# A change to a kernel

A Trainium2 kernel in raw Bass for eight cores. Each change is traced through the code before it is run; then its result is given, and at the end why.

## The inputs

From the reference program:

~~~python
D_MODEL = 1024
BATCH = 2
SEQ = 8192
DEPTH = 2
N_META = 16
CONV_WIDTH = 3
N_HEADS = 16
HEAD_DIM = 64
N_KV_HEADS = 4
Q_PER_KV = N_HEADS // N_KV_HEADS
WINDOW = 128
BLOCK = 128
ROPE_THETA = 10000.0
N_GROUPS = 4
EXPERTS_PER_GROUP = 8
N_EXPERTS = N_GROUPS * EXPERTS_PER_GROUP
TOP_K = 2
D_EXPERT = 256
N_A_LAYERS = DEPTH // 2
N_B_LAYERS = DEPTH - N_A_LAYERS
NORM_EPS = 1e-5
NEG_INF = -1e30
kernel_name = "yoco_shortconv_swa_sink_hier_moe"
def setup_inputs(seed: int = 0) -> dict:
    key = jax.random.key(seed)
    ks = jax.random.split(key, 21)
    D, F, E, G = D_MODEL, D_EXPERT, N_EXPERTS, N_GROUPS
    nrm = lambda k, s, sc: jax.random.normal(k, s, jnp.float32) * sc
    gain = lambda k, s: 1.0 + 0.02 * jax.random.normal(k, s, jnp.float32)
    return {
        "x": nrm(ks[0], (BATCH, SEQ, D), 1.0),
        "meta_tokens": nrm(ks[1], (N_META, D), 1.0),
        "conv_norm_g": gain(ks[2], (N_A_LAYERS, D)),
        "conv_w_in": nrm(ks[3], (N_A_LAYERS, D, 3 * D), D ** -0.5),
        "conv_w": nrm(ks[4], (N_A_LAYERS, CONV_WIDTH, D), CONV_WIDTH ** -0.5),
        "conv_w_out": nrm(ks[5], (N_A_LAYERS, D, D), D ** -0.5),
        "kv_norm_g": gain(ks[6], (D,)),
        "w_kv": nrm(ks[7], (D, 2 * N_KV_HEADS * HEAD_DIM), D ** -0.5),
        "attn_norm_g": gain(ks[8], (N_B_LAYERS, D)),
        "w_q": nrm(ks[9], (N_B_LAYERS, D, N_HEADS * HEAD_DIM), D ** -0.5),
        "w_o": nrm(ks[10], (N_B_LAYERS, N_HEADS * HEAD_DIM, D), (N_HEADS * HEAD_DIM) ** -0.5),
        "sinks": nrm(ks[11], (N_B_LAYERS, N_HEADS), 0.5),
        "ffn_norm_g": gain(ks[12], (DEPTH, D)),
        "router_group_w": nrm(ks[13], (DEPTH, D, G), D ** -0.5),
        "router_group_b": nrm(ks[14], (DEPTH, G), 0.01),
        "router_expert_w": nrm(ks[15], (DEPTH, D, E), D ** -0.5),
        "router_expert_b": nrm(ks[16], (DEPTH, E), 0.01),
        "w_gate": nrm(ks[17], (DEPTH, E, D, F), D ** -0.5),
        "w_up": nrm(ks[18], (DEPTH, E, D, F), D ** -0.5),
        "w_down": nrm(ks[19], (DEPTH, E, F, D), F ** -0.5),
        "final_norm_g": gain(ks[20], (D,)),
    }
~~~

## The kernel

This version passes the check below. Parts that the changes do not touch are left out, as marked.

~~~python
import numpy as np
from contextlib import ExitStack
import concourse.bass as bass
import concourse.mybir as mybir
from concourse.bass_utils import run_bass_kernel_spmd
F32 = mybir.dt.float32
BF16 = mybir.dt.bfloat16
ALU = mybir.AluOpType
AF = mybir.ActivationFunctionType
AX = mybir.AxisListType
I32 = mybir.dt.int32
U16 = mybir.dt.uint16
D = 1024
NCH = 8
# ... lines 15 to 21 left out
NE = 32
# ... lines 23 to 41 left out
NOV = [n_overflow(TT - 2), n_overflow(OWN)]
ALONE = 2
CONV_TILES = [(0, 130)] + [(HALO + TW * k, TW) for k in range(OWN // TW)]
# ... lines 45 to 51 left out
    def wait_ge(self, sem, n):
        n += self.start.get(sem.name, 0) if n > 0 else 0
        if n > self.seen.get(sem.name, 0):
            self.seen[sem.name] = n
            self.eng.wait_ge(sem, n)
SOFT = {"x", "win", "wout", "zero", "sc", "cp", "w", "xo", "wo", "yo", "wk", "wv", "ya", "yb", "cs", "tab", "wq", "woa", "fy"}
COPIED = [list(range(3, NE, 2)), list(range(NE))]
def build_program():
# ... lines 60 to 87 left out
    with ExitStack() as es:
        made, spare, start = {}, [], {}
        def S(name):
            if name not in made:
                fresh = name.rstrip("0123456789") in SOFT or not spare
                made[name] = es.enter_context(nc.semaphore(name)) if fresh else spare.pop()
            return made[name]
# ... lines 95 to 120 left out
        ps = es.enter_context(nc.psum_tensor("psb", [128, 4096], F32))
# ... lines 122 to 131 left out
        arena = sb(es, "arena", [128, 4, 6144], BF16)
        flat = arena[:, :, :].rearrange("p a b -> p (a b)")
# ... lines 134 to 152 left out
        SEQS = []
        for l in range(2):
            seq, done = [], 0
            for e in range(NE):
                seq.append(("m", e))
                late, of = e - ALONE + 2, NE - ALONE
                want = (late * NOV[l] + of - 1) // of if late > 0 else 0
                while done < min(want, NOV[l]):
                    seq.append(("o", done))
                    done += 1
            SEQS.append(seq)
# ... lines 164 to 185 left out
        def go(l, j):
            return j + NOV[0] * l
        nbar = [0]
        def barrier(waits, table=None):
# ... lines 190 to 195 left out
            if table is not None:
                overflow_dve(table)
# ... lines 198 to 202 left out
        def SS_pe(sq, bank, n, lo, hi):
            for c in range(lo, hi):
                mm = nc.tensor.matmul(ph(bank, 0, n), lhsT=onesb[:], rhs=sq[:, c, :n], start=(c == 0), stop=(c == NCH - 1))
            return mm
# ... lines 207 to 266 left out
        def dispatch_pe(l, d, i, B):
# ... lines 268 to 277 left out
            elif i == g["route"]:
# ... lines 279 to 281 left out
                for b in range(nb):
                    for c in range(NCH):
                        pe.wait_ge(S("x32"), 8 * D_ + c + 1)
                        mm = nc.tensor.matmul(ps[:, 3584 + 64 * b:3584 + 64 * b + 36], lhsT=B["x32"][:, c, 128 * b:128 * b + 128], rhs=B["wr"][:, c, :],
                                              start=(c == 0), stop=(c == NCH - 1))
                mm.then_inc(S("logits"), 1)
# ... lines 288 to 293 left out
            elif i == g["place"]:
# ... lines 295 to 301 left out
                for b in range(nb):
                    mm = nc.tensor.matmul(ps[:, base + 64:base + 96], lhsT=ones1[:], rhs=B["selb"][:, b, :], start=(b == 0), stop=(b == nb - 1))
                mm.then_inc(S("place"), 1)
        def rows_pe(l, d, b, B):
            pe.wait_ge(S("xnb"), 2 * tile_id(l, d) + 2)
            pv = ps[:, 3584:4096].bitcast(BF16)
            for c in range(NCH):
                mm = nc.tensor.transpose(out=pv[:, c * 128:(c + 1) * 128], in_=B["xnb"][:, c, 128 * b:128 * b + 128], identity=identb[:])
            mm.then_inc(S("rowsT"), 1)
# ... lines 311 to 371 left out
                V(nc.vector.scalar_tensor_tensor(out=T("den"), in0=T("dv"), scalar=1.0, in1=T("gsum"), op0=ALU.add, op1=ALU.mult))
                V(nc.vector.reciprocal(out=slotw[l][:, blk0:blk0 + nb, 0:1], in_=T("den")))
                nc.vector.tensor_tensor(out=slotw[l][:, blk0:blk0 + nb, 1:2], in0=slotw[l][:, blk0:blk0 + nb, 0:1], in1=T("dv"),
                                        op=ALU.mult).then_inc(S("slotw"), 1)
            elif i == g["send"]:
                dve.wait_ge(S("pick"), D_ + 1)
                V(nc.vector.tensor_reduce(out=B["sf"][:, 0:nb, :], in_=B["pick"][:, 0:nb, :, :], axis=AX.X, op=ALU.add))
                nc.vector.tensor_copy(out=slot[l][:, blk0:blk0 + nb, :], in_=B["sf"][:, 0:nb, :]).then_inc(S("slot"), 1)
        nrp = [0]
        def dispatch_pool(l, d, i, B):
            nb, D_ = TILES[l][d][1] // 128, tile_id(l, d)
            T = lambda k: B[k][:, 0:nb, :]
            row = lambda ap, w: ap.unsqueeze(1).to_broadcast([128, nb, w])
            def P(ins):
                nrp[0] += 1
                ins.then_inc(S("rp"), 1)
                pool.wait_ge(S("rp"), nrp[0])
            if i == STAGE[l]["slots"]:
                pool.wait_ge(S("cnt"), D_ + 1)
                pool.wait_ge(S("slot"), D_)
                P(nc.gpsimd.tensor_tensor(out=T("tt"), in0=T("pos"), in1=row(c_turn, 32), op=ALU.mult))
                P(nc.gpsimd.tensor_tensor(out=T("tt"), in0=T("tt"), in1=row(c_delta, 32), op=ALU.add))
                P(nc.gpsimd.tensor_scalar(out=T("val"), in0=T("pos"), scalar1=float(CAP), scalar2=None, op0=ALU.is_ge))
                P(nc.gpsimd.tensor_tensor(out=T("tt"), in0=T("tt"), in1=T("val"), op=ALU.mult))
                P(nc.gpsimd.tensor_tensor(out=T("tt"), in0=T("tt"), in1=T("pos"), op=ALU.add))
                P(nc.gpsimd.tensor_scalar(out=T("val"), in0=T("pos"), scalar1=128.0, scalar2=None, op0=ALU.is_ge))
                P(nc.gpsimd.tensor_tensor(out=T("val"), in0=T("val"), in1=row(c_rest, 32), op=ALU.mult))
                P(nc.gpsimd.tensor_tensor(out=T("tt"), in0=T("tt"), in1=T("val"), op=ALU.add))
                P(nc.gpsimd.tensor_tensor(out=T("val"), in0=T("tt"), in1=row(c_base, 32), op=ALU.add))
                nc.gpsimd.tensor_tensor(out=B["pick"][:, 0:nb, :, :], in0=B["sel"][:, 0:nb, :, :],
                                        in1=T("val").unsqueeze(2).to_broadcast([128, nb, 2, 32]), op=ALU.mult).then_inc(S("pick"), 1)
            if i != STAGE[l]["send"]:
                return
            for b in range(nb):
                bb = blk_id(l, d) + b
                q = bb % 2
                pool.wait_ge(S("slot"), tile_id(l, d) + 1)
                pool.wait_ge(S("xr"), bb + 1)
                if l == 0 and bb == 0:
                    pool.wait_ge(S("zero"), 16)
                for k in range(2):
                    scatter(xs[:], slot[l][:, blk_of(l, d) + b, k:k + 1], B["xr"][q][:].bitcast(U16), NSLOT - 1).then_inc(S("sc%d" % q), 16)
        def overflow_dve(l):
            J = NOV[l]
            room = arena[:, 3, :].bitcast(F32)
            le, lc = room[:, 800:800 + 32 * J], room[:, 800 + 32 * J:800 + 64 * J]
            O, at = {}, 512
            for k, n in (("nov", 32), ("cum", 32), ("ej", J), ("cp", J), ("bj", J), ("cn", J), ("ri", J), ("iv", J)):
                O[k] = room[:, at:at + n]
                at += n
            O["g"] = room[:, 0:512].rearrange("p (e x) -> p e x", e=32)
            le = le.rearrange("p (j x) -> p j x", j=J)
            lc = lc.rearrange("p (j x) -> p j x", j=J)
            jr = c_j[:, 0:J]
            def V(ins):
                nrv[0] += 1
                ins.then_inc(S("rv"), 1)
                dve.wait_ge(S("rv"), nrv[0])
            jx = lambda ap: ap.unsqueeze(2).to_broadcast([128, J, 32])
            xj = lambda ap: ap.unsqueeze(1).to_broadcast([128, J, 32])
            V(nc.vector.tensor_tensor(out=O["g"], in0=cnt[l][:].unsqueeze(2).to_broadcast([128, 32, 16]),
                                      in1=c_thr.unsqueeze(1).to_broadcast([128, 32, 16]), op=ALU.is_gt))
            V(nc.vector.tensor_reduce(out=O["nov"], in_=O["g"], axis=AX.X, op=ALU.add))
            V(nc.vector.tensor_tensor_scan(out=O["cum"], data0=c_one32, data1=O["nov"], initial=0.0, op0=ALU.mult, op1=ALU.add))
            V(nc.vector.tensor_tensor(out=le, in0=xj(O["cum"]), in1=jx(jr), op=ALU.is_le))
            V(nc.vector.tensor_reduce(out=O["ej"], in_=le, axis=AX.X, op=ALU.add))
            V(nc.vector.tensor_tensor(out=lc, in0=le, in1=xj(O["cum"]), op=ALU.mult))
            V(nc.vector.tensor_reduce(out=O["cp"], in_=lc, axis=AX.X, op=ALU.max))
            V(nc.vector.tensor_tensor(out=O["bj"], in0=jr, in1=O["cp"], op=ALU.subtract))
            V(nc.vector.tensor_tensor(out=le, in0=xj(c_i32), in1=jx(O["ej"]), op=ALU.is_equal))
            V(nc.vector.tensor_tensor(out=lc, in0=le, in1=xj(cnt[l][:]), op=ALU.mult))
            V(nc.vector.tensor_reduce(out=O["cn"], in_=lc, axis=AX.X, op=ALU.add))
            V(nc.vector.tensor_scalar(out=O["ri"], in0=O["bj"], scalar1=128.0, scalar2=c_p, op0=ALU.mult, op1=ALU.add))
            V(nc.vector.scalar_tensor_tensor(out=O["iv"], in0=O["cn"], scalar=-float(CAP), in1=O["ri"], op0=ALU.add, op1=ALU.is_le))
            V(nc.vector.tensor_scalar(out=O["iv"], in0=O["iv"], scalar1=float(1 << 20), scalar2=float(32 * CAP), op0=ALU.mult, op1=ALU.add))
            V(nc.vector.scalar_tensor_tensor(out=O["iv"], in0=O["ej"], scalar=float(OVROWS), in1=O["iv"], op0=ALU.mult, op1=ALU.add))
            V(nc.vector.tensor_tensor(out=O["iv"], in0=O["iv"], in1=O["ri"], op=ALU.add))
            V(nc.vector.tensor_scalar(out=O["ri"], in0=O["ri"], scalar1=-2.0, scalar2=float(-15 * OVROWS - 1), op0=ALU.mult, op1=ALU.add))
            V(nc.vector.scalar_tensor_tensor(out=O["ri"], in0=O["ej"], scalar=16.0, in1=O["ri"], op0=ALU.is_ge, op1=ALU.mult))
            V(nc.vector.tensor_tensor(out=O["iv"], in0=O["iv"], in1=O["ri"], op=ALU.add))
# ... lines 452 to 459 stand in the diff
            nc.gpsimd.dma_start(out=wb_d[l][e * 128:(e + 1) * 128, :], in_=wcat_d[l][e * 128:(e + 1) * 128, :]).then_inc(S("cp%d%d" % (l, i % 4)), 16)
        def load_w(l, e):
            g = gm(l, e)
            nc.gpsimd.dma_start(out=arena[:, g % 3, :], in_=wcat_d[l][e * 128:(e + 1) * 128, :]).then_inc(S("w%d" % (g % 3)), 16)
        def load_copied(l, e):
            g, i = gm(l, e), COPIED[l].index(e)
            sp.wait_ge(S("cp%d%d" % (l, i % 4)), 16 * (i // 4 + 1))
            nc.sync.dma_start(out=arena[:, g % 3, :], in_=wb_d[l][e * 128:(e + 1) * 128, :]).then_inc(S("wc%d" % (g % 3)), 16)
        def weights_at(l, e):
            g = gm(l, e)
            mine = [x for x in range(g + 1) if x % 3 == g % 3 and (x % NE in COPIED[x // NE]) == (e in COPIED[l])]
            return "wc%d" % (g % 3) if e in COPIED[l] else "w%d" % (g % 3), 16 * len(mine)
        nc.gpsimd.dma_start(out=h[:, :, x_cols(0)], in_=xT3[:, :, x_cols(0)]).then_inc(S("x0"), 16)
        nc.gpsimd.dma_start(out=triu[:], in_=triu_d[:]).then_inc(S("triu"), 16)
        nc.sync.dma_start(out=gains[:], in_=gains_d[:]).then_inc(S("consts"), 16)
        nc.sync.dma_start(out=ident[:], in_=ident_d[:]).then_inc(S("consts"), 16)
        nc.sync.dma_start(out=cst[:], in_=cst_d[:]).then_inc(S("consts"), 16)
        dve.wait_ge(S("consts"), 48)
        nc.vector.tensor_copy(out=identb[:], in_=ident[:])
        nc.vector.memset(ones1[:], 1.0)
        nc.vector.memset(onesb[:], 1.0 / D)
        nc.vector.memset(epsb[:], EPS)
        nc.vector.memset(cnt[0][:], 0.0)
        nc.vector.memset(cnt[1][:], 0.0).then_inc(S("made"), 1)
        pe.wait_ge(S("triu"), 16)
        for e in (pe, act, dve):
            e.wait_ge(S("made"), 1)
            e.wait_ge(S("consts"), 48)
        def phase_conv():
            with ExitStack() as st:
                w_out = sb(st, "w_out", [128, NCH, D], BF16)
                cw = sb(st, "cw", [128, 8, 3], F32)
                zrow = sb(st, "zrow", [128, D], BF16)
                rstd = sb(st, "rstdA", [128, TW], F32)
                xn = [sb(st, "xnA%d" % i, [128, NCH, TW], BF16) for i in range(2)]
                gcs = [sb(st, "gcs%d" % i, [128, TW], F32) for i in range(2)]
                u = sb(st, "u", [128, NCH, TW + 2], F32)
                cv = [sb(st, "cv%d" % i, [128, TW], F32) for i in range(4)]
                gbs = [sb(st, "gbs%d" % i, [128, TW], F32) for i in range(4)]
                y = [sb(st, "y%d" % i, [128, NCH, TW], BF16) for i in range(2)]
                B = dispatch_buffers(st, 0, sb(st, "xn32", [128, NCH, TW], F32)[:, :, :])
                NS = 8 * NT0
                STEPS = 8 * NT0 + 7 + 13
                def wcol(j, c, part):
                    a = (j % 2) * 3072 + (c * 3 + part) * 128
                    return arena[:, j // 2, a:a + 128]
                def conv_sp():
                    nc.sync.dma_start(out=cw[:], in_=cw_d[:]).then_inc(S("cw"), 16)
                    nc.sync.dma_start(out=B["wr"][:], in_=wr_d[0].rearrange("(c p) f -> p c f", p=128)).then_inc(S("rw0"), 16)
                    nc.sync.dma_start(out=B["rb"][:], in_=rb_d[0]).then_inc(S("rw0"), 16)
                def conv_pool():
                    for j in range(8):
                        if j == 1:
                            nc.gpsimd.dma_start(out=h[:, :, x_cols(1)], in_=xT3[:, :, x_cols(1)]).then_inc(S("x1"), 16)
                        nc.gpsimd.dma_start(out=arena[:, j // 2, (j % 2) * 3072:(j % 2) * 3072 + 3072], in_=w_in_d[j]).then_inc(S("win%d" % j), 16)
                    nc.gpsimd.dma_start(out=h[:, :, x_cols(2)], in_=xT3[:, :, x_cols(2)]).then_inc(S("x2"), 16)
                    for c in range(NCH):
                        nc.gpsimd.dma_start(out=w_out[:, c, :], in_=w_out_d[c * 128:(c + 1) * 128, :]).then_inc(S("wout"), 16)
                    for ti in range(3, NT0):
                        nc.gpsimd.dma_start(out=h[:, :, x_cols(ti)], in_=xT3[:, :, x_cols(ti)]).then_inc(S("x%d" % ti), 16)
                    pool.wait_ge(S("zrow"), 1)
                    nc.gpsimd.dma_start(out=xs[0:32 * CAP, :].rearrange("(a p) d -> p a d", p=128),
                                        in_=zrow[:].bitcast(U16).unsqueeze(1).to_broadcast([128, 32 * CAP // 128, D])).then_inc(S("zero"), 16)
                    for k in range(STEPS):
                        for d in range(NT0):
                            dispatch_pool(0, d, k - 8 * (d + 1) - 7, B)
                        if k >= 12 and k % 4 == 0 and (k - 12) // 4 < len(COPIED[0]):
                            pool.wait_ge(S("jval"), min(k, NS))
                            copy_w(0, (k - 12) // 4)
                        if k == NS - 1:
                            for e in range(3):
                                pool.wait_ge(S("jval"), NS - 8 + 2 * e + 2)
                                load_w(0, e)
                def J_pe(s):
                    ti, j = s // 8, s % 8
                    n = CONV_TILES[ti][1]
                    bA, bB = 2 * (j % 2), 2 * (j % 2) + 1
                    pe.wait_ge(S("win%d" % j), 16)
                    pe.wait_ge(S("xnA"), 8 * ti + 8)
                    pe.wait_ge(S("gbs"), s - 1)
                    for part, (bank, half) in enumerate(((bA, 0), (bA, 1), (bB, 0))):
                        if part == 2:
                            pe.wait_ge(S("u"), s - 1)
                        for c in range(NCH):
                            mm = nc.tensor.matmul(ph(bank, half, n), lhsT=wcol(j, c, part), rhs=xn[ti % 2][:, c, :n],
                                                  start=(c == 0), stop=(c == NCH - 1))
                        if part:
                            mm.then_inc(S(("jgate", "jval")[part - 1]), 1)
                def WOUT_pe(d, o):
# ... lines 549 to 552 left out
                    for jo in (2 * o, 2 * o + 1):
                        for c in range(NCH):
                            mm = nc.tensor.matmul(ph(4 + o % 2, jo % 2, n), lhsT=w_out[:, c, jo * 128:(jo + 1) * 128], rhs=y[d % 2][:, c, :n],
                                                  start=(c == 0), stop=(c == NCH - 1))
                    mm.then_inc(S("wo"), 1)
                def SSA_pe(ti, half):
# ... lines 559 to 561 left out
                    mm = SS_pe(xn[ti % 2], 6, CONV_TILES[ti][1], 4 * half, 4 * half + 4)
                    if half:
                        mm.then_inc(S("ssA"), 1)
# ... lines 565 to 686 left out
                    dve.wait_ge(S("logits"), NT0)
                    dve.wait_ge(S("xnb"), 2 * NT0)
                    dve.wait_ge(S("uhalo"), NS)
                conv_sp()
                conv_pool()
                conv_pe()
                conv_act()
                conv_dve()
                barrier([("sc%d" % q, sc_count(q, NKB)) for q in range(2)], 0)
                retire(("jgate", "jval", "gcs", "gbs", "u", "uhalo", "tap0", "tap1", "tap2", "ymul", "xnA"), NS)
                retire(("wo", "hadd"), 4 * NT0)
                retire(("ssA", "lnA", "rsA"), NT0)
        def phase_moe(l):
            with ExitStack() as st:
                T2 = CAP - 128
                J = NOV[l]
                seq = SEQS[l]
                K = len(seq)
                G0 = len(SEQS[0]) * l
                wov = sb(st, "wov", [128, 6144], BF16)
                xo = [sb(st, "xo%d" % i, [128, D], BF16) for i in range(5)]
                xg = [sb(st, "xg%d" % i, [128, D], BF16) for i in range(3)]
                xh = [sb(st, "xh%d" % i, [128, D], BF16) for i in range(2)]
                xT = [sb(st, "xT%d" % i, [128, NCH, CAP], BF16) for i in range(5)]
                xU = [sb(st, "xU%d" % i, [128, NCH, 128], BF16) for i in range(3)]
                sil = [sb(st, "sil%d" % i, [128, 2, CAP], F32) for i in range(2)]
                hd = [sb(st, "hd%d" % i, [128, 2, CAP], BF16) for i in range(2)]
                ym = [sb(st, "ym%d" % i, [128, D], F32) for i in range(2)]
                yh = [sb(st, "yh%d" % i, [T2, D], F32) for i in range(2)]
                yo = [sb(st, "yo%d" % i, [128, D], F32) for i in range(2)]
                def w_of(kind, i):
                    if kind == "m":
                        return arena[:, gm(l, i) % 3, :]
                    return arena[:, 3, :] if go(l, i) % 2 == 0 else wov[:, :]
                def wait_weights(kind, i):
                    if kind == "m":
                        name, n = weights_at(l, i)
                        pe.wait_ge(S(name), n)
                    else:
                        pe.wait_ge(S("wo%d" % (go(l, i) % 2)), 16 * (go(l, i) // 2 + 1))
                def load_x(e):
                    g = gm(l, e)
                    if e % 4 == 0:
                        gh = e // 4 + 8 * l
                        sp.wait_ge(S("turn"), turn_id[("h", l, e // 4 - 2)] + 1 if e >= 8 else 0)
                        nc.sync.dma_start(out=xh[gh % 2][:].bitcast(U16), in_=xs[4096 + e * T2:4096 + e * T2 + 128, :]).then_inc(S("xh%d" % (gh % 2)), 16)
                    sp.wait_ge(S("turn"), turn_id[("m", l, e - 3)] + 1 if e >= 3 else 0)
                    nc.sync.dma_start(out=xg[g % 3][:].bitcast(U16), in_=xs[e * 128:(e + 1) * 128, :]).then_inc(S("xg%d" % (g % 3)), 16)
                def moe_sp():
                    for q in range(2):
                        sp.wait_ge(S("sc%d" % q), sc_count(q, NKB + 16 * l))
                    for e in range(3):
                        load_x(e)
                    for k in range(K):
                        for kk in (0, 1, 2, 3) if k == 0 else (k + 3,):
                            if kk < K and seq[kk][0] == "m" and seq[kk][1] + 3 < NE:
                                load_x(seq[kk][1] + 3)
                        kind, i = seq[k]
                        if kind == "m":
                            g = gm(l, i)
                            sp.wait_ge(S("ymc"), g + 1)
                            nc.sync.dma_start(out=ys[i * 128:(i + 1) * 128, :], in_=ym[g % 2][:].bitcast(I32)).then_inc(S("ym%d" % (g % 2)), 16)
                            if i + 3 < NE and i + 3 in COPIED[l]:
                                sp.wait_ge(S("down"), G0 + k + 1)
                                load_copied(l, i + 3)
                            sp.wait_ge(S("y67"), G0 + k + 1)
                            nc.sync.dma_start(out=ys[4096 + i * T2:4096 + (i + 1) * T2, :], in_=yh[g % 2][:].bitcast(I32)).then_inc(S("yh%d" % (g % 2)), 16)
                def load_xo(j):
                    g = go(l, j)
                    pool.wait_ge(S("turn"), turn_id[("o", l, j - 5)] + 1 if j >= 5 else 0)
                    gather(xo[g % 5][:].bitcast(U16), o_rx[l][:, j:j + 1], xs[:], NSLOT - 1).then_inc(S("xo%d" % (g % 5)), 16)
                def load_wo(j):
                    g = go(l, j)
                    pool.wait_ge(S("down"), unit_o[(l, j - 2)] + 1 if j >= 2 else 0)
                    if j == 0 and len(COPIED[l]) == NE:
                        for q in range(4):
                            pool.wait_ge(S("cp%d%d" % (l, q)), 16 * (NE // 4))
                    gather(w_of("o", j), o_rw[l][:, j:j + 1], (wb_d if len(COPIED[l]) == NE else wcat_d)[l][:], NE * 128 - 1).then_inc(S("wo%d" % (g % 2)), 16)
                def moe_pool():
# ... lines 766 to 779 stand in the diff
                                load_xo(seq[kk][1] + 5)
# ... lines 781 to 792 stand in the diff
                        pool.wait_ge(S("down"), max(unit_m[(0, 29)], unit_o[(0, NOV[0] - 1)]) + 1)
                        nc.gpsimd.dma_start(out=flat[:, 16384:18432], in_=wk_d[:]).then_inc(S("wk"), 16)
                        nc.gpsimd.dma_start(out=flat[:, 18432:20480], in_=wv_d[:]).then_inc(S("wv"), 16)
                def turn_pe(t, src):
                    n = turn_id[t]
                    if n >= 2:
                        name, v = turn_free[n - 2]
                        pe.wait_ge(S(name), v)
                    pv = ps[:, (n % 2) * 512:(n % 2) * 512 + 512].bitcast(BF16)
                    for c in range(NCH):
                        mm = nc.tensor.transpose(out=pv[:, c * 128:(c + 1) * 128], in_=src[:, c * 128:(c + 1) * 128], identity=identb[:])
                    mm.then_inc(S("turn"), 1)
                def XT_pe(k):
                    kind, i = seq[k]
                    if kind == "o":
                        g = go(l, i)
                        pe.wait_ge(S("xo%d" % (g % 5)), 16 * (g // 5 + 1))
                        turn_pe(("o", l, i), xo[g % 5])
                        return
                    if i % 4 == 0:
                        gh = i // 4 + 8 * l
                        pe.wait_ge(S("xh%d" % (gh % 2)), 16 * (gh // 2 + 1))
                        turn_pe(("h", l, i // 4), xh[gh % 2])
                    g = gm(l, i)
                    pe.wait_ge(S("xg%d" % (g % 3)), 16 * (g // 3 + 1))
                    turn_pe(("m", l, i), xg[g % 3])
                def x_of(kind, i):
                    return (xT[gm(l, i) % 5], CAP) if kind == "m" else (xU[go(l, i) % 3], 128)
                def GU_pe(k):
                    kind, i = seq[k]
                    G = G0 + k
                    x_, n = x_of(kind, i)
                    w_ = w_of(kind, i)
                    wait_weights(kind, i)
                    if kind == "m":
                        pe.wait_ge(*free_of(("h", l, i // 4)))
                    pe.wait_ge(*free_of((kind, l, i)))
                    pe.wait_ge(S("sil"), G)
                    for q in range(4):
                        bank, f = 2 + q // 2, q % 2
                        if q == 2:
                            pe.wait_ge(S("hd"), G)
                        for c in range(NCH):
                            col = (q // 2) * 2048 + c * 256 + f * 128
                            mm = nc.tensor.matmul(ps[:, bank * 512 + f * n:bank * 512 + (f + 1) * n], lhsT=w_[:, col:col + 128], rhs=x_[:, c, 0:n],
                                                  start=(c == 0), stop=(c == NCH - 1))
                        if f:
                            mm.then_inc(S(("gate", "up")[q // 2]), 1)
                def free_of(t):
                    name, v = turn_free[turn_id[t]]
                    return S(name), v
                def DN_pe(k):
                    kind, i = seq[k]
                    G = G0 + k
                    w_ = w_of(kind, i)
                    pe.wait_ge(S("hd"), G + 1)
                    parts = [(0, 128, 4), (128, CAP, 6)] if kind == "m" else [(0, 128, 6)]
                    for (a, b, bank) in parts:
                        if bank == 4:
                            pe.wait_ge(S("ymc"), gm(l, i))
                        else:
                            pe.wait_ge(S("y67"), G)
                        for f in range(2):
                            for half in range(2):
                                col = 4096 + f * 1024 + half * 512
                                mm = nc.tensor.matmul(ps[0:b - a, (bank + half) * 512:(bank + half + 1) * 512], lhsT=hd[G % 2][:, f, a:b],
                                                      rhs=w_[:, col:col + 512], start=(f == 0), stop=(f == 1))
                        mm.then_inc(S("down128" if bank == 4 else "down"), 1)
                def moe_pe():
                    XT_pe(0)
                    XT_pe(1)
                    GU_pe(0)
                    XT_pe(2)
                    for k in range(K):
                        if k + 1 < K:
                            GU_pe(k + 1)
                        if k + 3 < K:
                            XT_pe(k + 3)
                        DN_pe(k)
                def XT_act(k):
                    kind, i = seq[k]
                    if kind == "o":
                        return
                    n = turn_id[("m", l, i)]
                    act.wait_ge(S("turn"), n + 1)
                    act.wait_ge(S("up"), unit_m[(l, i - 5)] + 1 if i >= 5 else 0)
                    nc.scalar.activation(out=xT[gm(l, i) % 5][:, :, 0:128], in_=ps[:, (n % 2) * 512:(n % 2) * 512 + 512].bitcast(BF16).rearrange("p (c x) -> p c x", c=NCH),
                                         func=AF.Copy).then_inc(S("xt_act"), 1)
                def GU_act(k):
                    kind, i = seq[k]
                    G = G0 + k
                    n = CAP if kind == "m" else 128
                    act.wait_ge(S("gate"), G + 1)
                    act.wait_ge(S("hd"), G - 1)
                    nc.scalar.activation(out=sil[G % 2][:, :, 0:n], in_=ps[:, 1024:1024 + 2 * n].rearrange("p (f x) -> p f x", f=2),
                                         func=AF.Silu).then_inc(S("sil"), 1)
                def DN_act(k):
                    kind, i = seq[k]
                    G = G0 + k
                    act.wait_ge(S("down"), G + 1)
                    if kind == "m":
                        g = gm(l, i)
                        act.wait_ge(S("yh%d" % (g % 2)), 16 * (g // 2))
                        nc.scalar.activation(out=yh[g % 2][:], in_=ps[0:T2, 3072:4096], func=AF.Copy).then_inc(S("y67"), 1)
                    else:
                        g = go(l, i)
                        act.wait_ge(S("yo%d" % (g % 2)), 16 * (g // 2))
                        nc.scalar.activation(out=yo[g % 2][:], in_=ps[:, 3072:4096], func=AF.Copy).then_inc(S("y67"), 1)
                def moe_act():
                    XT_act(0)
                    XT_act(1)
                    GU_act(0)
                    XT_act(2)
                    for k in range(K):
                        if k + 1 < K:
                            GU_act(k + 1)
                        if k + 3 < K:
                            XT_act(k + 3)
                        DN_act(k)
                def XT_dve(k):
                    kind, i = seq[k]
                    if kind == "o":
                        n = turn_id[("o", l, i)]
                        dve.wait_ge(S("turn"), n + 1)
                        dve.wait_ge(S("up"), unit_o[(l, i - 3)] + 1 if i >= 3 else 0)
                        nc.vector.tensor_copy(out=xU[go(l, i) % 3][:], in_=ps[:, (n % 2) * 512:(n % 2) * 512 + 512].bitcast(BF16).rearrange("p (c x) -> p c x", c=NCH)
                                              ).then_inc(S("xt_dve"), 1)
                    elif i % 4 == 0:
                        n = turn_id[("h", l, i // 4)]
                        pv = ps[:, (n % 2) * 512:(n % 2) * 512 + 512].bitcast(BF16).rearrange("p (c x) -> p c x", c=NCH)
                        dve.wait_ge(S("turn"), n + 1)
                        for r in range(4):
                            dve.wait_ge(S("up"), unit_m[(l, i + r - 5)] + 1 if i + r >= 5 else 0)
                            nc.vector.tensor_copy(out=xT[gm(l, i + r) % 5][:, :, 128:CAP], in_=pv[:, :, 32 * r:32 * r + 32]).then_inc(S("xt_dve"), 1)
                def GU_dve(k):
                    kind, i = seq[k]
                    G = G0 + k
                    n = CAP if kind == "m" else 128
                    dve.wait_ge(S("up"), G + 1)
                    dve.wait_ge(S("sil"), G + 1)
                    dve.wait_ge(S("down"), G - 1)
                    nc.vector.tensor_tensor(out=hd[G % 2][:, :, 0:n], in0=ps[:, 1536:1536 + 2 * n].rearrange("p (f x) -> p f x", f=2),
                                            in1=sil[G % 2][:, :, 0:n], op=ALU.mult).then_inc(S("hd"), 1)
                def DN_dve(k):
                    kind, i = seq[k]
                    if kind == "m":
                        g = gm(l, i)
                        dve.wait_ge(S("down128"), g + 1)
# ... lines 941 to 946 stand in the diff
                    XT_dve(2)
                    for k in range(K):
                        if k + 1 < K:
                            GU_dve(k + 1)
                        if k + 3 < K:
                            XT_dve(k + 3)
                        DN_dve(k)
                moe_sp()
                moe_pool()
                moe_pe()
                moe_act()
                moe_dve()
                barrier(ys_landed(l))
        def ys_landed(l):
            nm, no = NE * (l + 1), NOV[0] + (NOV[1] if l else 0)
            return [("%s%d" % (w, p), 16 * ((n + 1 - p) // 2)) for w, n in (("ym", nm), ("yh", nm), ("yo", no)) for p in range(2)]
        def phase_stream():
            with ExitStack() as st:
                tiles = TILES[0]
                NT = len(tiles)
                R = 6
                wq3 = flat[:, 0:8192].rearrange("p (c d) -> p c d", c=NCH)
                wo3 = flat[:, 8192:16384].rearrange("p (c d) -> p c d", c=NCH)
                wk3 = flat[:, 16384:18432].rearrange("p (c d) -> p c d", c=NCH)
                wv3 = flat[:, 18432:20480].rearrange("p (c d) -> p c d", c=NCH)
                x32 = flat[:, 20480:24576].bitcast(F32).rearrange("p (c x) -> p c x", c=NCH)
                y1 = [sb(st, "y1_%d" % i, [128, D], F32) for i in range(2)]
                y2 = [sb(st, "y2_%d" % i, [128, D], F32) for i in range(2)]
                cs = [sb(st, "cs%d" % i, [128, 2, TW], BF16) for i in range(2)]
                kvalid = sb(st, "kvalid", [128, 3, NKB], F32)
                esc = sb(st, "esc", [128, 2], F32)
                mask = sb(st, "mask", [128, 256], BF16)
                tab = [sb(st, "tab%d" % i, [128, 1024], BF16) for i in range(2)]
                KA = sb(st, "KA", [128, R * 128], BF16)
                KB = sb(st, "KB", [128, R * 128], BF16)
                Vc = sb(st, "Vc", [128, 4, 4, 128], BF16)
                Vp = sb(st, "Vp", [128, 6, 4, 128], BF16)
                rstd = sb(st, "rstdK", [128, TW], F32)
                xk = sb(st, "xk", [128, NCH, TW], BF16)
                xq = sb(st, "xq", [128, NCH, TW], BF16)
                rp = [sb(st, "rp%d" % i, [128, TW], F32) for i in range(4)]
                QA = [sb(st, "QA%d" % i, [128, 4, TW], BF16) for i in range(2)]
                QB = [sb(st, "QB%d" % i, [128, 4, TW], BF16) for i in range(2)]
                OT = [sb(st, "OT%d" % i, [128, NCH, TW], BF16) for i in range(2)]
                PT = [sb(st, "PT%d" % i, [128, 1024], BF16) for i in range(3)]
                es32 = [x_[0:1, :, :].rearrange("p c x -> p (c x)").bitcast(F32) for x_ in (xk, xq)]
                rden = [sb(st, "rden%d" % i, [64, 512], F32) for i in range(2)]
                B = dispatch_buffers(st, 1, x32)
                STEPS = 8 * (NT - 1) + 34 + 11
                blks = [t0 + b0 for (t0, n) in tiles for b0 in range(0, n, 128)]
                NBK = len(blks)
                def ring(kb):
                    return (kb + 1) % R
                def blocks(ti):
                    return range(blk_of(0, ti), blk_of(0, ti) + tiles[ti][1] // 128)
                def k_rope(ti):
                    return 0 if ti == 0 else 1 + 5 * (ti - 1)
                def q_rope(ti, i):
                    return 2 + 5 * (ti - 1) + i
                def last_rope(ti):
                    return 0 if ti == 0 else q_rope(ti, 3)
                def tiles_at(k, off, lo=0):
                    t = (k - off) // 8
                    return [t] if (k - off) % 8 == 0 and lo <= t < NT else []
                def part_at(k, off, n, lo=1):
                    return [(t, k - off - 8 * t) for t in range(lo, NT) if 0 <= k - off - 8 * t < n]
                OUT = (28, 29, 32, 33)
                def unit(ti, ui):
                    return 8 * (ti - 1) + ui
                def gather_y(b):
                    if b >= NBK:
                        return
                    p = b % 2
                    pool.wait_ge(S("zt"), 2 * (b - 2) + 2)
                    gather(y1[p][:].bitcast(I32), slot[0][:, b, 0:1], ys[:], NSLOT - 1).then_inc(S("ya%d" % p), 16)
                    pool.wait_ge(S("zmix"), b - 1)
                    gather(y2[p][:].bitcast(I32), slot[0][:, b, 1:2], ys[:], NSLOT - 1).then_inc(S("yb%d" % p), 16)
                def load_cs(ti):
                    if ti >= NT:
                        return
# ... lines 1027 to 1124 left out
                def PROJ_pe(ti, w3, x_, col):
                    n = tiles[ti][1]
                    for half in range(2):
                        for c in range(NCH):
                            mm = nc.tensor.matmul(ph(4, half, n), lhsT=w3[:, c, col + half * 128:col + half * 128 + 128], rhs=x_[:, c, :n],
                                                  start=(c == 0), stop=(c == NCH - 1))
                    mm.then_inc(S("proj"), 1)
                def VPROJ_pe(ti):
# ... lines 1133 to 1135 left out
                    for b in blocks(ti):
                        bi = b - blk_of(0, ti)
                        for c in range(NCH):
                            mm = nc.tensor.matmul(ph(4, bi), lhsT=xk[:, c, 128 * bi:128 * bi + 128], rhs=wv3[:, c, :],
                                                  start=(c == 0), stop=(c == NCH - 1))
                    mm.then_inc(S("vproj"), 1)
                def SC_pe(ti, s):
# ... lines 1143 to 1149 left out
                    for n_, (K_, Q_) in enumerate(((KA, QA), (KB, QB))):
                        for m in range(2):
                            gs = slice(32 * (g0 + m), 32 * (g0 + m) + 32)
                            mm = nc.tensor.matmul(psum[m][:, :].rearrange("p (i x) -> p i x", i=4), lhsT=K_[gs, r * 128:r * 128 + 128],
                                                  rhs=Q_[q][gs, :, 128 * qb:128 * qb + 128], start=(n_ == 0), stop=(n_ == 1))
                    mm.then_inc(S("score"), 1)
                def PV_pe(ti, v):
                    V_ = unit(ti, v)
# ... lines 1158 to 1164 left out
                    for kbi, lhs in enumerate((Vp[:, (cur - 1) % 6, g, :], Vc[:, cur % 4, g, :])):
                        mm = nc.tensor.matmul(psum[bank][:, :], lhsT=lhs, rhs=PT[(2 * (V_ // 2) + kbi) % 3][:, (v % 2) * 512:(v % 2) * 512 + 512],
                                              start=(kbi == 0), stop=(kbi == 1))
                    mm.then_inc(S("pv"), 1)
                def OPROJ_pe(ti, o):
# ... lines 1170 to 1173 left out
                    for jo in (2 * o, 2 * o + 1):
                        for c in range(NCH):
                            mm = nc.tensor.matmul(ph(5, jo % 2, n), lhsT=wo3[:, c, jo * 128:(jo + 1) * 128], rhs=OT[ti % 2][:, c, :n],
                                                  start=(c == 0), stop=(c == NCH - 1))
                    mm.then_inc(S("oproj"), 1)
                def ZADD_pe(ti, b, hf):
# ... lines 1180 to 1182 left out
                    for c4 in range(4):
                        c = hf * 4 + c4
                        mm = nc.tensor.transpose(out=psum[6][:, c4 * 128:(c4 + 1) * 128], in_=y1[b % 2][:, c * 128:(c + 1) * 128], identity=ident[:])
                    mm.then_inc(S("zt"), 1)
# ... lines 1187 to 1229 left out
                def PV_act(ti, v):
                    V_ = unit(ti, v)
# ... lines 1232 to 1257 left out
                def stream_act():
# ... lines 1259 to 1263 left out
                    for k in range(STEPS):
# ... lines 1265 to 1274 left out
                        for ti in tiles_at(k, 7):
                            act.wait_ge(S("xh"), 2 * ti)
                            RS_act("K", ti, rstd, 6, tiles[ti][1])
# ... lines 1278 to 1284 left out
                        for ti in tiles_at(k, 5):
# ... lines 1286 to 1289 left out
                            SQ_act("K", xk, t0, n, 0, NCH)
# ... lines 1291 to 1372 left out
        def phase_final():
            with ExitStack() as st:
# ... lines 1375 to 1433 left out
                def final_pe():
                    for k in range(STEPS):
                        b = k - 2
                        if 0 <= b < NB:
                            pe.wait_ge(S("fmix"), b + 1)
                            pe.wait_ge(S("fadd"), 2 * (b - 3) + 2)
                            for c in range(NCH):
                                bank = 2 * (b % 3) + c // 4
                                mm = nc.tensor.transpose(out=ps[:, bank * 512 + (c % 4) * 128:bank * 512 + (c % 4) * 128 + 128],
                                                         in_=y1[b % AHEAD][:, c * 128:(c + 1) * 128], identity=ident[:])
                            mm.then_inc(S("fturn"), 1)
# ... lines 1445 to 1496 left out
def prep_shared(inp):
    f = lambda a: np.ascontiguousarray(a, dtype=np.float32)
    S = {}
# ... lines 1500 to 1540 left out
    down = e32 >= 16
    put("turn", np.where(down, -2.0, 0.0)[None])
    first = 32 * CAP + np.where(down, (e32 - 16) * OVROWS + OVROWS - 1 + CAP, e32 * OVROWS - CAP)
# ... lines 1544 to 1577 left out
    S = prep_shared(inp)
    in_maps = []
    for core in range(8):
# ... lines 1581 to 1588 left out
    for core in range(8):
# ... lines 1590 to 1592 left out
~~~

## The check

Each version is built for the chip and then run in the instruction-level simulator with its race detector on. The run must end, and the outputs must be finite and agree with the reference within bounds. A version can fail by a data race, a semaphore race, a deadlock, NaN or inf, wrong values, a read of memory that it has not written, or a refusal by the build. The simulator fills memory that was never written with NaN and refuses most reads of bytes that still belong to an earlier tile. The race detector takes semaphore waits and drains, with what follows from them, as order. Queue order serves between TensorE's matmuls and transposes, except in the row-tile case below; on another engine it does not order a compute instruction's write after an earlier compute instruction's read, whatever the distance. It also counts as data races, when nothing orders them, two engines on one PSUM bank and 32-partition quadrant, reads included; two matmuls from different row tiles of one tiling mode into one bank and quadrant; and two Pool instructions in which different Q7 cores both read or both write the same 16 partitions, the cores being counted from each operand's start partition. A wait on an engine's compute instruction covers its earlier compute instructions. Most reads of SBUF or PSUM bytes last written under another tensor's name are refused, padding included.

## Change 1, to the kernel above

~~~diff
--- before.py
+++ after.py
@@ -452,8 +452,8 @@
             V(nc.vector.tensor_copy(out=o_rx[l][:], in_=O["iv"]))
             V(nc.vector.tensor_scalar(out=O["ri"], in0=O["ej"], scalar1=128.0, scalar2=c_p, op0=ALU.mult, op1=ALU.add))
             nc.vector.tensor_copy(out=o_rw[l][:], in_=O["ri"]).then_inc(S("table"), 1)
-            dve.wait_ge(S("table"), 2 * l + 1)
-            nc.vector.memset(arena[:, 3, :], 0.0).then_inc(S("table"), 1)
+            dve.wait_ge(S("table"), 3 * l + 1)
+            nc.vector.memset(arena[:, 3, :].bitcast(F32), 0.0).then_inc(S("table"), 1)
         def copy_w(l, i):
             e = COPIED[l][i]
             pool.wait_ge(S("cp%d%d" % (l, i % 4)), 16 * (i // 4))
@@ -766,14 +766,16 @@
                     for q in range(2):
                         pool.wait_ge(S("sc%d" % q), sc_count(q, NKB + 16 * l))
                     for i in range(5):
-                        nc.gpsimd.memset(xo[i][:], 0.0)
-                    nc.gpsimd.memset(wov[:], 0.0).then_inc(S("cleared"), 1)
+                        mm = nc.gpsimd.memset(xo[i][:].bitcast(F32), 0.0)
+                    mm.then_inc(S("cleared"), 1)
                     pool.wait_ge(S("cleared"), l + 1)
-                    pool.wait_ge(S("table"), 2 * l + 2)
+                    pool.wait_ge(S("table"), 3 * l + 1)
                     for j in range(5):
                         load_xo(j)
                     for j in range(2):
+                        pool.wait_ge(S("table"), 3 * l + 2 + go(l, j) % 2)
                         load_wo(j)
+                    late = 0
                     for k in range(K):
                         for kk in (0, 1, 2, 3) if k == 0 else (k + 3,):
                             if kk < K and seq[kk][0] == "o" and seq[kk][1] + 5 < J:
@@ -781,12 +783,18 @@
                         kind, i = seq[k]
                         if kind == "m":
                             if i + 3 < NE and i + 3 not in COPIED[l]:
-                                pool.wait_ge(S("down"), G0 + k + 1)
-                                load_w(l, i + 3)
+                                if k + 1 < K and seq[k + 1][0] == "o" and seq[k + 1][1] + 2 < J:
+                                    late = i + 3
+                                else:
+                                    pool.wait_ge(S("down"), G0 + k + 1)
+                                    load_w(l, i + 3)
                         else:
                             g = go(l, i)
                             if i + 2 < J:
                                 load_wo(i + 2)
+                            if late:
+                                load_w(l, late)
+                                late = 0
                             pool.wait_ge(S("y67"), G0 + k + 1)
                             scatter(ys[:], o_rx[l][:, i:i + 1], yo[g % 2][:].bitcast(I32), NSLOT - 1).then_inc(S("yo%d" % (g % 2)), 16)
                     if l == 0:
@@ -941,6 +949,7 @@
                         dve.wait_ge(S("ym%d" % (g % 2)), 16 * (g // 2))
                         nc.vector.tensor_copy(out=ym[g % 2][:], in_=ps[:, 2048:3072]).then_inc(S("ymc"), 1)
                 def moe_dve():
+                    nc.vector.memset(wov[:].bitcast(F32), 0.0).then_inc(S("table"), 1)
                     XT_dve(0)
                     XT_dve(1)
                     GU_dve(0)
~~~

### Trace

1. Hunks in order.
 - `overflow_dve`: the wait before the arena clear goes from `2 * l + 1` to `3 * l + 1`, and the clear writes `arena[:, 3, :]` through an F32 view.
 - `moe_pool` prologue: `xo` clears use F32 views; the last one increments "cleared"; the Pool clear of `wov` goes; the "table" wait is split into `3 * l + 1` and `3 * l + 2 + go(l, j) % 2`; `late = 0` is added.
 - `moe_pool` loop: some `load_w(l, i + 3)` calls move behind the next overflow unit's `load_wo(i + 2)`.
 - `moe_dve`: DVE clears `wov` first and increments "table".

2. Count of "table". Layer 0: the `o_rw` copy makes 1, the arena clear 2, the `wov` clear 3. Layer 1: 4, 5, 6. The waits are 3l+1 = 1 and 4, 3l+2 = 2 and 5, 3l+3 = 3 and 6. All printed increments come from DVE: `overflow_dve` runs inside `barrier`, and `moe_dve` runs after it. The barrier that calls table 1 is not printed, but the old values 2l+1 and 2l+2 already needed layer 1 to follow layer 0. Can the wov increment satisfy a wait meant for the arena clear? It is later on the same engine; the check states that a wait covers earlier instructions of the engine, and the Trainium skill's tensor engine page gives DVE a strict FIFO. The counts match.

3. Arena clear. The scratch `room` is in `arena[:, 3, :]`. The last reader is `nc.vector.tensor_copy(out=o_rw[l][:], in_=O["ri"])`, which carries the increment to 3l+1; DVE waits on exactly that value before clearing. The `o_rx` copy, an earlier reader of `O["iv"]`, is under `V`, which waits on "rv". The view is 6144 bf16 = 12288 B = 3072 F32, the whole slot, the same view as `room`. VectorE into SBUF with a 4-byte dtype is legal.

4. `xo` clears. Each is 1024 bf16 = 512 F32, every byte covered. Five memsets on Pool, only the last with `then_inc(S("cleared"), 1)`; `pool.wait_ge(S("cleared"), l + 1)` stands before the first gather and covers the earlier four under the check's rule. One increment per layer gives 1 and 2. `mm` is assigned in the loop and used just after it. Closed by that wait.

5. `load_xo` now follows only 3l+1. It reads `o_rx[l]` and `xs` and writes `xo`. `o_rx` is written before the `o_rw` copy on DVE, so 3l+1 covers it. It touches neither arena nor `wov`, so the dropped 2l+2 is not needed here. `xs` is covered by the unchanged "sc" waits.

6. First `load_wo` calls. `w_of("o", j)` is `arena[:, 3, :]` for even `go`, else `wov`. Even go waits for 3l+2 (arena clear), odd for 3l+3 (wov clear). Layer 0: j = 0 waits 2, j = 1 waits 3. Layer 1 with NOV[0] odd: j = 0 waits 6 and writes `wov`; j = 1 asks for 5, already seen, and writes arena 3. Either parity agrees with its buffer. The gather reads `o_rw`, covered by 3l+1. Later gathers (j >= 2) wait on "down" of unit j-2, the previous reader of the slot.

7. `wov` clear on DVE. All 12288 B are written under the name `wov`, so rows that the layer's first gather into it skips still hold zeros. Could DVE clear while the previous phase's buffer in those bytes is still in use? The clear comes after the barrier. `wov` is the first allocation of its stack; if space is handed out from the bottom, it lies over `w_out` (16 KiB, loaded by DMA, read by PE) after conv and over `y1_0`, `y1_1`, `y2_0` (4 KiB each, exactly 12 KiB) after the stream. Those DMAs are waited on by their consumers, and the engines meet at the barrier. Pool's "sc" waits used to stand before its clear, but the scatters read `xr`, allocated in the dispatch buffers at the end of the stack, not at its start. The barrier body is left out. No overlap with an outstanding DMA appears on the printed lines.

8. Can DVE's clear hold up anything in a cycle? It has no wait in front of it within `moe_dve`; Pool waits for it, and it waits for nobody after the barrier. No.

9. Late load, first concern: is the ordering lost? The old wait was `S("down") >= G0 + k + 1`. It is now skipped when unit k+1 is an overflow j with j + 2 < J. At k+1, `load_wo(j + 2)` runs first and waits `unit_o[(l, j)] + 1`. As "down" is one increment per unit (bank 4 parts go to "down128"), that is G0 + k + 2, one more than the old value. Then `load_w(l, late)` writes slot `gm % 3` of expert i, whose last read was DN of unit k. Example: m at k = 1, o at k = 2: the wait is 3, the old one 2. The order is kept, stronger.

10. Is a late load ever lost? It is set only when seq[k + 1] is "o", and the very next trip takes the else branch; `late` is i + 3 >= 3, so it is truthy. Two overflows in a row clear it at the first. At the last trips `k + 1 < K` guards the index, and i + 3 < NE guards the expert. In layer 1 every expert is in COPIED, so `late` stays 0. In layer 0 only even experts from 4 on come this way.

11. Does the delay make a cycle? Pool at k+1 waits for DN(k+1). PE before that needs GU(k+2) and XT(k+4). If unit k+2 is expert i+1, its weights were asked for at expert i-2, at worst one trip late, before trip k. If it is overflow j+1, its weights were asked for at unit j-1, or in the prologue for j = 0. `xo` runs five overflows ahead, and its `load_xo` for k+4 is issued at the top of trip k+1, ahead of this wait. ACT's `yo` wait for j needs scatter j-2, issued trips earlier. The delayed expert i+3 is first needed by GU after m units i+1 and i+2. Old code already waited at this same `load_wo`. No cycle.

12. "w%d" order. The deferred load stays in the same per-slot order, as the slot's next load comes three experts later at the earliest; `weights_at` counts remain right. The wk/wv load after the loop keeps its "down" wait.

13. Weighing. No fault was found. The riskiest new access is the odd `load_wo` into `wov`, now cleared by another engine; it closes with `pool.wait_ge(S("table"), 3 * l + 2 + go(l, j) % 2)`. The residue is the unprinted barrier and any unprinted use of "table". The forecast is a pass.

Verdict before the run: it passes the check (chance of passing: 90 in 100).

### Result

The version passed the check. It also gave the right result on a Trainium2 chip.

## Why change 1 passed

A near version failed with a data race:

~~~text
RaceCondition: Single-core race (core 0)
WRITE(sb150_wov) without proper synchronization with prior op WRITE(sb150_wov) which is DVE instruction #1701, but this WRITE is only synchronized with DVE instructions through #1700. The current op is SDMA packets on SWDGE queue 0 (qPoolDynamic) engines 0,1,2,3,4,5,6,7,8,9,10,11,12,13,14,15 (#320 on engine 0).
Prior Instruction I-21106 : DVE Memset out=[dt.float32@sb150_wov_set:[[3072, 128], [1, 3072]]] mode=Const constant=0  update:S[table]++1
[cut]
~~~

From that version to this one:

~~~diff
--- before.py
+++ after.py
@@ -774,5 +774,5 @@
                         load_xo(j)
                     for j in range(2):
-                        pool.wait_ge(S("table"), 3 * l + 2 + j)
+                        pool.wait_ge(S("table"), 3 * l + 2 + go(l, j) % 2)
                         load_wo(j)
                     late = 0
~~~

The near version breaks at the first `load_wo` of layer 1. `w_of` picks the buffer by `go(l, j) % 2`, and `go` is `j + NOV[0] * l`. "table" in layer 1 counts 4 for `o_rw`, 5 for the arena clear, 6 for the `wov` clear.

This version waits `3 * l + 2 + go(l, j) % 2`, so an even `go` waits 5 and writes the arena, and an odd one waits 6 and writes `wov`.

The near version waited `3 * l + 2 + j`. In layer 0 that is the same value. In layer 1 with `NOV[0]` odd, j = 0 writes `wov` after waiting only for 5. The message fits: the DMA's write to `sb150_wov` is ordered through DVE instruction #1700, while the memset of it, with `update:S[table]++1`, is #1701. Among the printed lines only the `load_wo` gather writes `wov` by DMA. The body of `n_overflow`, from which `NOV` is set, is left out, but the two versions wait for the same counts unless `NOV[0]` is odd, so the failure of one and the pass of the other show that it is odd.

The deciding rule is in the code and the message: a DMA may write a cleared buffer only after a wait or a drain that covers that clear, as here the wait that reaches the clear's own increment. The later `late` loads keep their order through `load_wo`'s larger "down" wait.

The trace in hindsight. The outcome was reached by the right cause: step 6 worked the odd case, "j = 0 waits 6 and writes `wov`", and step 13 named that wait as the riskiest access.

Step 11 has one false remark: "its `load_xo` for k+4 is issued at the top of trip k+1". What is issued there is `load_xo(seq[kk][1] + 5)`, five overflows past unit k+4, and it waits for that unit's own "turn". The conclusion stands, since PE issues that turn before DN of k+1.

Step 7 rested on a guess at placement and, with step 13, on the left-out barrier. The simulator pass settles that no race shows there in this run, and the run on a chip gave the right result.

To carry over. When one counted semaphore covers the clears of two alternating buffers, check that the waited count follows the same index as the buffer choice, including the offset a second layer adds, and not the local loop index.
